# A change to a kernel

A Trainium2 kernel in Tile for eight cores. Each change is traced through the code before it is run; then its result is given, and at the end why.

## The reference

~~~python
import math
import jax, jax.numpy as jnp
from jax import lax
import numpy as np
D_MODEL = 2048
BATCH = 1
SEQ = 256
DEPTH = 1
GRID_W = 64
CTX_LEN = 256
CONV_WIDTH = D_MODEL // 2
CONV_TAPS = 3
N_DIFF_HEADS = 8
DIFF_HEAD_DIM = 64
ATTN_WIDTH = N_DIFF_HEADS * 2 * DIFF_HEAD_DIM
ROPE_THETA = 10000.0
AXIS_ROT = DIFF_HEAD_DIM // 2
Q_BLOCK = 128
RMS_EPS = 1e-6
QK_SCALE = DIFF_HEAD_DIM ** -0.5
A_OFF = 0
Q_OFF = A_OFF + 4 * CONV_WIDTH
K_OFF = Q_OFF + ATTN_WIDTH
V_OFF = K_OFF + ATTN_WIDTH
ZB_OFF = V_OFF + ATTN_WIDTH
G_OFF = ZB_OFF + ATTN_WIDTH
PROJ_COLS = G_OFF + 2 * D_MODEL
kernel_name = "hybrid_shortconv_diffattn_dit_block"
def _rms(x):
    xf = x.astype(jnp.float32)
    return (xf * lax.rsqrt(jnp.mean(xf * xf, axis=-1, keepdims=True) + RMS_EPS)).astype(x.dtype)
def _axial_rope_tables(n_tokens, dtype):
    rows = n_tokens // GRID_W
    row = jnp.repeat(jnp.arange(rows, dtype=jnp.float32), GRID_W)
    col = jnp.tile(jnp.arange(GRID_W, dtype=jnp.float32), rows)
    inv_freq = ROPE_THETA ** (-jnp.arange(0, AXIS_ROT, 2, dtype=jnp.float32) / AXIS_ROT)
    ang_r = row[:, None] * inv_freq
    ang_c = col[:, None] * inv_freq
    ang = jnp.concatenate([ang_r, ang_r, ang_c, ang_c], axis=-1)
    return jnp.cos(ang).astype(dtype), jnp.sin(ang).astype(dtype)
def _rotate_half(y):
    y1, y2 = jnp.split(y, 2, axis=-1)
    return jnp.concatenate([-y2, y1], axis=-1)
def _apply_axial_rope(t, cos, sin):
    tr, tc = jnp.split(t, 2, axis=-1)
    rot = jnp.concatenate([_rotate_half(tr), _rotate_half(tc)], axis=-1)
    return t * cos[:, None, None, :] + rot * sin[:, None, None, :]
def _heads_qk(t):
    return t.reshape(t.shape[0], t.shape[1], N_DIFF_HEADS, 2, DIFF_HEAD_DIM)
def _heads_v(t):
    return t.reshape(t.shape[0], t.shape[1], N_DIFF_HEADS, 2 * DIFF_HEAD_DIM)
def _diff_softmax_mix(q, k, v, lam):
    s = jnp.einsum("bqhcd,bkhcd->bchqk", q, k).astype(jnp.float32)
    p = jax.nn.softmax(s, axis=-1)
    a = p[:, 0] - lam * p[:, 1]
    return jnp.einsum("bhqk,bkhe->bqhe", a.astype(v.dtype), v)
def _latent_diff_attention(q, k_lat, v_lat, k_ctx, v_ctx, lam):
    b, s = q.shape[0], q.shape[1]
    k = jnp.concatenate([k_lat, k_ctx], axis=1)
    v = jnp.concatenate([v_lat, v_ctx], axis=1)
    n_blk = s // Q_BLOCK
    q_blocks = q.reshape(b, n_blk, Q_BLOCK, N_DIFF_HEADS, 2, DIFF_HEAD_DIM).transpose(1, 0, 2, 3, 4, 5)
    out = lax.map(lambda qb: _diff_softmax_mix(qb, k, v, lam), q_blocks)
    return out.transpose(1, 0, 2, 3, 4).reshape(b, s, N_DIFF_HEADS, 2 * DIFF_HEAD_DIM)
def _short_conv_branch(p_a, conv_w, w_out_a):
    xa, gb, gc, za = jnp.split(p_a, 4, axis=-1)
    u = gc * xa
    up = jnp.pad(u, ((0, 0), (1, 1), (0, 0)))
    y = conv_w[0] * up[:, :-2] + conv_w[1] * up[:, 1:-1] + conv_w[2] * up[:, 2:]
    return (gb * y * jax.nn.silu(za)) @ w_out_a
def _diff_attn_out(o, zb, subln_w, lam_init, w_out_b):
    o = _rms(o) * subln_w * (1.0 - lam_init)
    o = o.reshape(o.shape[0], o.shape[1], ATTN_WIDTH)
    return (o * jax.nn.silu(zb)) @ w_out_b
def _merge(y_a, y_b, p_g, w_o):
    g_a, g_b = jnp.split(jax.nn.sigmoid(p_g), 2, axis=-1)
    return (g_a * y_a + g_b * y_b) @ w_o
def setup_float32(seed: int = 0) -> dict:
    key = jax.random.key(0)
    ks = jax.random.split(key, 14)
    f32 = jnp.float32
    x = jax.random.normal(ks[0], (BATCH, SEQ, D_MODEL), f32)
    c = jax.random.normal(ks[1], (BATCH, D_MODEL), f32)
    ctx = jax.random.normal(ks[2], (BATCH, CTX_LEN, D_MODEL), f32)
    c_ctx = jax.random.normal(ks[3], (D_MODEL,), f32)
    w_ada = jax.random.normal(ks[4], (DEPTH, D_MODEL, 3 * D_MODEL), f32) * (0.5 * D_MODEL ** -0.5)
    b_ada = jax.random.normal(ks[5], (DEPTH, 3 * D_MODEL), f32) * 0.01
    w_in = jax.random.normal(ks[6], (DEPTH, D_MODEL, PROJ_COLS), f32) * (D_MODEL ** -0.5)
    conv_w = jax.random.normal(ks[7], (DEPTH, CONV_TAPS, CONV_WIDTH), f32) * (CONV_TAPS ** -0.5)
    diff_lambda = jax.random.normal(ks[8], (DEPTH, 4, DIFF_HEAD_DIM), f32) * 0.1
    subln_w = 1.0 + 0.01 * jax.random.normal(ks[9], (DEPTH, 2 * DIFF_HEAD_DIM), f32)
    w_out_a = jax.random.normal(ks[10], (DEPTH, CONV_WIDTH, D_MODEL), f32) * (CONV_WIDTH ** -0.5)
    w_out_b = jax.random.normal(ks[11], (DEPTH, ATTN_WIDTH, D_MODEL), f32) * (ATTN_WIDTH ** -0.5)
    w_o = jax.random.normal(ks[12], (DEPTH, D_MODEL, D_MODEL), f32) * (D_MODEL ** -0.5)
    final_norm_w = 1.0 + 0.01 * jax.random.normal(ks[13], (D_MODEL,), f32)
    return {"x": x, "c": c, "ctx": ctx, "c_ctx": c_ctx, "w_ada": w_ada, "b_ada": b_ada,
            "w_in": w_in, "conv_w": conv_w, "diff_lambda": diff_lambda, "subln_w": subln_w,
            "w_out_a": w_out_a, "w_out_b": w_out_b, "w_o": w_o, "final_norm_w": final_norm_w}
def reference_float32(x, c, ctx, c_ctx, w_ada, b_ada, w_in, conv_w, diff_lambda, subln_w,
              w_out_a, w_out_b, w_o, final_norm_w):
    cos, sin = _axial_rope_tables(x.shape[1], x.dtype)
    for l in range(DEPTH):
        lam_init = 0.8 - 0.6 * math.exp(-0.3 * l)
        dl = diff_lambda[l].astype(jnp.float32)
        lam = jnp.exp(jnp.sum(dl[0] * dl[1])) - jnp.exp(jnp.sum(dl[2] * dl[3])) + lam_init
        shift, scale, gate = jnp.split(jax.nn.silu(c) @ w_ada[l] + b_ada[l], 3, axis=-1)
        c_shift, c_scale, c_gate = jnp.split(jax.nn.silu(c_ctx) @ w_ada[l] + b_ada[l], 3, axis=-1)
        h = _rms(x) * (1.0 + scale[:, None]) + shift[:, None]
        hc = _rms(ctx) * (1.0 + c_scale) + c_shift
        if l + 1 < DEPTH:
            pc = hc @ w_in[l]
            q_c = _heads_qk(pc[..., Q_OFF:K_OFF]) * QK_SCALE
            k_c = _heads_qk(pc[..., K_OFF:V_OFF])
            v_c = _heads_v(pc[..., V_OFF:ZB_OFF])
            o_c = _diff_softmax_mix(q_c, k_c, v_c, lam)
            y_ac = _short_conv_branch(pc[..., A_OFF:Q_OFF], conv_w[l], w_out_a[l])
            y_bc = _diff_attn_out(o_c, pc[..., ZB_OFF:G_OFF], subln_w[l], lam_init, w_out_b[l])
            ctx_next = ctx + c_gate * _merge(y_ac, y_bc, pc[..., G_OFF:], w_o[l])
        else:
            pkv = hc @ w_in[l][:, K_OFF:ZB_OFF]
            k_c = _heads_qk(pkv[..., :ATTN_WIDTH])
            v_c = _heads_v(pkv[..., ATTN_WIDTH:])
            ctx_next = ctx
        p = h @ w_in[l]
        q = _apply_axial_rope(_heads_qk(p[..., Q_OFF:K_OFF]), cos, sin) * QK_SCALE
        k = _apply_axial_rope(_heads_qk(p[..., K_OFF:V_OFF]), cos, sin)
        v = _heads_v(p[..., V_OFF:ZB_OFF])
        o = _latent_diff_attention(q, k, v, k_c, v_c, lam)
        y_a = _short_conv_branch(p[..., A_OFF:Q_OFF], conv_w[l], w_out_a[l])
        y_b = _diff_attn_out(o, p[..., ZB_OFF:G_OFF], subln_w[l], lam_init, w_out_b[l])
        x = x + gate[:, None] * _merge(y_a, y_b, p[..., G_OFF:], w_o[l])
        ctx = ctx_next
    return _rms(x) * final_norm_w
_drawn_inputs = setup_float32
def setup_float32(seed=0):
    import zlib
    import numpy as np
    out = dict(_drawn_inputs(seed))
    spreads = {}
    factors = {'b_ada': 7.352, 'diff_lambda': 8.0, 'subln_w': 8.0, 'final_norm_w': 5.563}
    for name, (base, spread) in spreads.items():
        noise = np.random.default_rng([zlib.crc32(name.encode()), seed]).standard_normal(out[name].shape)
        drawn = base * np.exp(spread * noise) if base else spread * noise
        out[name] = __import__('jax').numpy.asarray(drawn.astype(out[name].dtype))
    for name, factor in factors.items():
        out[name] = (out[name] * factor).astype(out[name].dtype)
    return out
def setup_inputs():
    return {k: jnp.asarray(v).astype(jnp.bfloat16) for k, v in setup_float32(0).items()}
def reference(**inputs):
    out = reference_float32(**{k: v.astype(jnp.float32) for k, v in inputs.items()})
    return jax.tree.map(lambda v: v.astype(jnp.bfloat16), out)
~~~

## The kernel

This version passes the check below.

~~~python
import math
import numpy as np
import concourse.bass as bass
from concourse import mybir
from concourse.kernels.custom_comms.operand import DstId, remote_transfer
from concourse.libnrt import PhysicalAddress, get_dma_mask_from_physical, logical_to_physical_core_id
P = 128
D = 2048
KT = 16
T = 256
CW = 1024
Q_OFF = 4096
K_OFF = 5120
V_OFF = 6144
ZB_OFF = 7168
G_OFF = 8192
EPS = 1e-6
LAM_INIT = 0.8 - 0.6 * math.exp(0.0)
QK = 64 ** -0.5
LAG = 4
WARM = (10, 4, 10)
COLS = ("core_a", "core_b", "hbm")
def input_shard_spec():
    return {
        "x": (None, None, COLS),
        "ctx": (None, None, COLS),
        "conv_w": (None, None, COLS),
        "w_out_a": (None, None, COLS),
        "w_out_b": (None, None, COLS),
        "w_o": (None, None, COLS),
        "final_norm_w": (COLS,),
    }
def _tables():
    rows = T // 64
    inv = (10000.0 ** (-np.arange(0, 32, 2, dtype=np.float32) / 32)).astype(np.float32)
    inv = np.concatenate([inv, inv])[:, None]
    ar, ac = inv * np.arange(rows, dtype=np.float32), inv * np.arange(64, dtype=np.float32)
    parts = []
    for f in (np.cos, np.sin):
        by_row = np.concatenate([f(ar), np.ones_like(ar)], 0)
        by_col = np.concatenate([np.ones_like(ac), f(ac)], 0)
        parts += [np.tile(by_row, (2, 1)), np.tile(by_col, (2, 1))]
    rot = np.zeros((P, P), np.float32)
    for m in range(P):
        base, j = m // 32 * 32, m % 32
        if j < 16:
            rot[base + j + 16, m] = -1.0
        else:
            rot[base + j - 16, m] = 1.0
    return np.concatenate([*parts, rot], 1).astype(mybir.dt.np(mybir.dt.bfloat16))
def _peers(arm):
    node = arm.node_id_4 & 1
    base = arm.logical - arm.logical % 8
    return [logical_to_physical_core_id(base + r, node) for r in range(8)], arm.logical % 8
def _engines(src, dst, n, taken=0):
    free = get_dma_mask_from_physical(src, dst) & ~taken
    mine = [e for e in range(15, -1, -1) if free >> e & 1][:n]
    assert len(mine) == n
    return sum(1 << e for e in mine)
def kernel(tc, ins, outs):
    nc = tc.nc
    bf, f32, i32 = mybir.dt.bfloat16, mybir.dt.float32, mybir.dt.int32
    A = mybir.AluOpType
    F = mybir.ActivationFunctionType
    E = mybir.EngineType
    X = mybir.AxisListType.X
    out = outs[0]
    w_in, w_ada, w_o = ins["w_in"][0], ins["w_ada"][0], ins["w_o"][0]
    w_oa, w_ob = ins["w_out_a"][0], ins["w_out_b"][0]
    V, S, G, SY, TE = nc.vector, nc.scalar, nc.gpsimd, nc.sync, nc.tensor
    table = nc.inline_tensor(_tables(), name="rope_tab")
    with (
        tc.sbuf_pool(name="sb", bufs=1) as sb,
        tc.psum_pool(name="pmm", bufs=3) as pmm,
        tc.psum_pool(name="pst", bufs=3) as pst,
        tc.psum_pool(name="ptr", bufs=2) as ptr,
    ):
        def tl(name, shape, dt=bf, tag=None):
            return sb.tile(shape, dt, name=name, tag=tag or name)
        def mm_tile():
            return pmm.tile([P, 512], f32, name="mm")
        def st_tile():
            return pst.tile([P, 512], f32, name="st")
        def tr_tile():
            return ptr.tile([P, 1024], bf, name="tr")
        def after(i, *deps):
            for d in deps:
                tc.add_manual_dep(i.ins, d.ins.name, mybir.DependencyInfo(mybir.DependencyClass.Sync, mybir.DependencyReason.DATA),
                                  reason="order of exchanges")
        def rsqrt16(m, name, mid=None):
            a = tl(name + "_a", [P, 1], f32)
            y = tl(name + "_y", [P, 1], f32)
            V.tensor_scalar(y[:].bitcast(i32), m.bitcast(i32), -0.5, float(0x5F3759DF), A.mult, A.add)
            V.scalar_tensor_tensor(a[:], y[:], m, y[:], A.mult, A.mult)
            V.tensor_scalar(y[:], a[:], -3.0, y[:], A.add, A.mult)
            if mid:
                mid()
            V.scalar_tensor_tensor(a[:], y[:], m, y[:], A.mult, A.mult)
            V.tensor_scalar(y[:], a[:], -12.0, y[:], A.add, A.mult)
            return y
        bulk = []
        def load(dst, src):
            i = SY.dma_start(out=dst, in_=src)
            if len(bulk) >= LAG:
                after(i, bulk[-LAG])
            bulk.append(i)
            return i
        xc = tl("xc", [P, 2, 2, 256])
        cin = tl("cin", [P, 2, KT])
        NR = T // 64
        tab = tl("tab", [P, 2 * (NR + 64) + P])
        cs = [tl(n, [P, T]) for n in ("cosT", "sinT")]
        idt = tl("idt", [P, 256])
        ident, onesq = idt[:, 0:128], idt[:, 128:256]
        cosT, sinT, rot = cs[0][:], cs[1][:], tab[:, 2 * (NR + 64):]
        ones = onesq[0:1, :]
        first = SY.dma_start(out=xc[:, 0], in_=ins["x"][0].rearrange("(t p) c -> p t c", p=P))
        S.dma_start(out=xc[:, 1], in_=ins["ctx"][0].rearrange("(t p) c -> p t c", p=P))
        z_e = [tl(f"z_e{i}", [P, 8, 256]) for i in range(2)]
        S.dma_start(out=cin[:, 0], in_=ins["c"][0].rearrange("(p k) -> p k", p=P))
        G.dma_start(out=cin[:, 1], in_=ins["c_ctx"][:].rearrange("(p k) -> p k", p=P))
        b_r = tl("b_r", [1, 768])[:, :]
        cw = tl("cw", [P, 4])
        cst = tl("cst", [P, 8], f32)
        dl = tl("dl", [P, 256])
        fw = tl("fw", [P, 256])
        wada = tl("wada", [P, 3, KT, 256])
        wav = w_ada.rearrange("(p k) c -> p k c", p=P)
        def load_ada(s):
            off = (2048, 0, 4096)[s]
            for q in range(4):
                src = wav[:, 4 * q:4 * q + 4, bass.ds(pid * 256 + off, 256)]
                r = load(wada[:, s, 4 * q:4 * q + 4], src)
                if s == 1 and q == 0:
                    SY.dma_start(out=b_r.rearrange("o (s c) -> o s c", s=3),
                             in_=ins["b_ada"][:].rearrange("o (s c) -> o s c", s=3)[:, :, bass.ds(pid * 256, 256)])
        hold = []
        for arm in tc.SwitchCoreId([E.SP], n=256):
            at = 2048 + arm.logical % 8 * 256
            for q in range(4):
                bulk.append(SY.dma_start(out=wada[:, 0, 4 * q:4 * q + 4], in_=wav[:, 4 * q:4 * q + 4, at:at + 256]))
                tc.add_manual_dep(bulk[-1].ins, first.ins.name,
                                  mybir.DependencyInfo(mybir.DependencyClass.NoSync, mybir.DependencyReason.DATA), reason="order on SP")
        del bulk[:-4]
        pid = SY.partition_id()
        load_ada(1)
        wiv = w_in.rearrange("(k p) c -> p k c", p=P)
        par, pair = pid & 1, pid >> 1
        sec_off = [(Q_OFF, ZB_OFF), (K_OFF, V_OFF), (0, 1024), (2048, 3072)]
        wsec = []
        for i, (e, o) in enumerate(sec_off):
            w = tl(f"w_s{i}", [P, KT, 256])
            for q in range(4):
                if i < 2:
                    ks = slice(q % 2 * 8 + q // 2, q % 2 * 8 + 8, 2)
                    if (i, q) in ((0, 3), (1, 0)):
                        a = ks.start
                        hold.append(load(w[:, a:a + 4:2], wiv[:, a:a + 4:2, bass.ds(pair * 256 + par * (o - e) + e, 256)]))
                        bulk.pop()
                        ks = slice(a + 4, ks.stop, 2)
                else:
                    ks = slice(4 * q, 4 * q + 4)
                r = load(w[:, ks], wiv[:, ks, bass.ds(pair * 256 + par * (o - e) + e, 256)])
            wsec.append(w)
            if i == 1:
                after(SY.dma_start(out=tab[:], in_=table[:, :]), bulk[-1])
        wg = tl("wg", [P, 2, KT, 256])
        for s in range(2):
            for q in range(4):
                load(wg[:, s, 4 * q:4 * q + 4], wiv[:, 4 * q:4 * q + 4, bass.ds(pid * 256 + G_OFF + s * D, 256)])
            if s == 0:
                load_ada(2)
        wo = tl("wo", [P, KT, 256])
        for q in range(4):
            load(wo[:, 4 * q:4 * q + 4], w_o.rearrange("(k p) c -> p k c", p=P)[:, 4 * q:4 * q + 4])
        wout = tl("wout", [P, 2, 8, 256])
        for s, w in ((0, w_oa), (1, w_ob)):
            for q in range(2):
                r = load(wout[:, s, 4 * q:4 * q + 4], w.rearrange("(k p) c -> p k c", p=P)[:, 4 * q:4 * q + 4])
        hold.append(r)
        xres = xc[:, 0]
        ss_m = tl("ss_m", [P, 4], f32)
        ss_e = tl("ss_e", [P, 8, 4], f32)
        h_m = [[tl(f"h_m{w}{i}", [P, 256]) for i in range(2)] for w in range(2)]
        h_e = [[tl(f"h_e{w}{i}", [P, 8, 256]) for i in range(2)] for w in range(2)]
        e0 = tl("e0", [P, 2, 512])
        e1 = tl("e1", [P, 2, 256])
        e2 = tl("e2", [P, 2, 512])
        d0 = tl("d0", [P, 2, 512])
        d1 = tl("d1", [P, 2, 256])
        d2 = tl("d2", [P, 2, 512])
        ua_m = tl("ua_m", [P, T])
        ua_e = tl("ua_e", [P, 8, T])
        ub_m = [tl(f"ub_m{i}", [P, P]) for i in range(2)]
        ub_e = [tl(f"ub_e{i}", [P, 8, P]) for i in range(2)]
        m_m = [[tl(f"m_m{i}{j}", [P, P]) for j in range(2)] for i in range(2)]
        m_e = [[tl(f"m_e{i}{j}", [P, 8, P]) for j in range(2)] for i in range(2)]
        z_m = [tl(f"z_m{i}", [P, 256]) for i in range(2)]
        s_m = [tl(f"s_m{i}", [P, 2], f32) for i in range(2)]
        s_e = [tl(f"s_e{i}", [P, 8, 2], f32) for i in range(2)]
        shared = [ss_e, *h_e[0], *h_e[1], d0, d1, d2, ua_e, *ub_e, *m_e[0], *m_e[1], *z_e, *s_e]
        wz = tl("wz", [P, 384])
        tiny = tl("tiny", [P, 17], f32)
        V.memset(tiny[:], EPS / 16)
        eps16 = tiny[:, 1:17]
        V.memset(wz[:], 0.0)
        V.memset(onesq, 1.0)
        S.activation(tiny[:, 0:1], tiny[:, 0:1], F.Tanh)
        with (
            tc.collective(replica_groups=[list(range(8))], shared_outs=[t[:] for t in shared], sems=25) as cc,
            tc.manual_schedule(engines={E.PE, E.DVE, E.Activation, E.Pool}),
        ):
            sems = iter(cc.sems)
            def gather(dst, src):
                s = next(sems)
                inc = cc.remote_dma_broadcast_einops(dst, src, remote_sem=s, repeat="R p f -> S p R f")
                cc.wait_inc(s, inc, acquire=[dst])
            def pair_swap(dst, src, rest=None):
                s = next(sems)
                for arm in tc.SwitchCoreId([E.Pool], n=256):
                    phys, me = _peers(arm)
                    own, to = me % 2, phys[me ^ 1]
                    mask = _engines(arm.pa.phys, to, 16)
                    cc.remote_dma(dst[:, own], src[:, 1 - own], remote_sem=s, pid=PhysicalAddress.from_phys(to).pnc,
                                  routing_id=arm.pa.rid, dma_engine_mask=mask)
                    G.tensor_copy(dst[:, own], src[:, own])
                    if rest:
                        rest(me)
                cc.wait_inc(s, 16, acquire=[dst[:]])
            def to_rank0(*pairs, done=None):
                ss = [next(sems) for _ in pairs]
                for arm in tc.SwitchCoreId([E.Pool], n=256):
                    phys, me = _peers(arm)
                    mask = _engines(arm.pa.phys, phys[0], 8)
                    for s, (dst, src) in zip(ss, pairs):
                        cc.remote_dma(dst[:, me], src, remote_sem=s, pid=PhysicalAddress.from_phys(phys[0]).pnc,
                                      routing_id=arm.pa.rid, dma_engine_mask=mask, local_sem=done)
                    if me == 0:
                        for s, (dst, src) in zip(ss, pairs):
                            cc.wait_inc(s, 64, acquire=[dst])
            def warm(n):
                p = mm_tile() if n else None
                for i in range(n):
                    TE.matmul(p[:, 0:256], wz[:, 0:128], wz[:, 128:384], start=True, stop=True)
            G.affine_select(out=ident, in_=onesq, compare_op=A.is_equal, fill=0.0, base=0, pattern=[[-1, P]], channel_multiplier=1)
            for w in range(2):
                for t in range(2):
                    sq = tl(f"sq{w}{t}", [P, 256])
                    o = ss_m[:, 2 * w + t:2 * w + t + 1]
                    if w and t:
                        S.activation(sq[:], xc[:, w, t], F.Square, accum_out=o)
                    else:
                        V.scalar_tensor_tensor(sq[:], xc[:, w, t], 1.0, xc[:, w, t], A.mult, A.mult, accum_out=o)
            gather(ss_e[:], ss_m[:])
            th = tl("th_c", [P, 2, KT], f32)
            S.activation(th[:], cin[:], F.Tanh, scale=0.5)
            sc_f = tl("sc_f", [P, 2, KT], f32)
            V.scalar_tensor_tensor(sc_f[:], th[:], 1.0, cin[:], A.add, A.mult)
            sc = tl("sc", [P, KT, 2])
            V.tensor_scalar(sc[:].rearrange("p k c -> p c k"), sc_f[:], 0.5, None, A.mult)
            pa = [mm_tile(), st_tile()]
            mod_m = tl("mod_m", [P, 8], f32)
            def ada_out(s):
                return pa[s][:, 0:32].rearrange("p (t x) -> p t x", t=2)[:, :, 0:2]
            def ada_bias(s):
                for t in range(2):
                    TE.matmul(pa[s][:, 16 * t:16 * t + 16], b_r[:, (1 - s) * 256 + t * 128:(1 - s) * 256 + t * 128 + 128], ones[:, 0:16], start=False, stop=False)
            def ada_cols(s, ks):
                if ks[0] == 0:
                    TE.matmul(pa[s][:, 0:32], wz[:, 0:128], wz[:, 128:160], start=True, stop=False)
                for k in ks:
                    for t in range(2):
                        TE.matmul(pa[s][:, 16 * t:16 * t + 16], wada[:, s, k, t * 128:t * 128 + 128], sc[:, k, :].unsqueeze(1).broadcast_to([P, 8, 2]), start=False, stop=False)
                    if k == 7 and s == 1:
                        ada_bias(s)
                if ks[-1] == KT - 1 and s == 1:
                    TE.matmul(pa[s][:, 0:32], wz[:, 0:128], wz[:, 128:160], start=False, stop=True)
            warm(WARM[0])
            ada_cols(0, range(KT))
            warm(WARM[1])
            ms = tl("ms", [P, 4], f32)
            V.tensor_reduce(ms[:], ss_e[:].rearrange("p r c -> p c r"), X, A.add)
            V.tensor_scalar(ms[:], ms[:], 1.0 / D, EPS, A.mult, A.add)
            ry = tl("ry", [P, 4], f32)
            ra = tl("ra", [P, 4], f32)
            V.tensor_scalar(ry[:].bitcast(i32), ms[:].bitcast(i32), -0.5, float(0x5F3759DF), A.mult, A.add)
            for c in (-3.0, -12.0):
                V.tensor_tensor(ra[:], ry[:], ry[:], A.mult)
                V.tensor_tensor(ra[:], ra[:], ms[:], A.mult)
                V.scalar_tensor_tensor(ry[:], ra[:], c, ry[:], A.add, A.mult)
            xn = tl("xn", [P, 2, 2, 256])
            for w in range(2):
                for t in range(2):
                    V.tensor_scalar(xn[:, w, t], xc[:, w, t], ry[:, 2 * w + t:2 * w + t + 1], 1.0 / 16, A.mult, A.mult)
            ada_cols(1, range(4))
            ada_bias(0)
            TE.matmul(pa[0][:, 0:32], wz[:, 0:128], wz[:, 128:160], start=False, stop=True)
            V.tensor_scalar(mod_m[:, 0:4].rearrange("p (t w) -> p t w", t=2), ada_out(0), 1.0, None, A.add)
            ada_cols(1, range(4, 8))
            xT = []
            def transposed(w):
                pt = tr_tile()
                for i in range(2):
                    for t in range(2):
                        TE.transpose(pt[:, (i * 2 + t) * 128:(i * 2 + t + 1) * 128], xn[:, w, t, i * 128:(i + 1) * 128], ident)
                xT.append(pt)
            transposed(0)
            hs0 = tl("hs0", [P, 256], f32)
            V.tensor_scalar(hs0[:], xT[0][:, 0:256], mod_m[:, 0:1], None, A.mult)
            ada_cols(1, range(8, 12))
            transposed(1)
            ada_cols(1, range(12, KT))
            def modulate(w, i, eng):
                o, src = h_m[w][i][:], xT[w][:, i * 256:(i + 1) * 256]
                a, b = mod_m[:, i * 2 + w:i * 2 + w + 1], mod_m[:, 4 + i * 2 + w:4 + i * 2 + w + 1]
                if eng is S:
                    return S.activation(o, src, F.Identity, scale=a, bias=b)
                return V.tensor_scalar(o, src, a, b, A.mult, A.add)
            for i in range(2):
                hf = slice(i * 128, (i + 1) * 128)
                V.tensor_tensor(h_m[0][0][:, hf], hs0[:, hf], pa[1][:, 0:1].broadcast_to([P, 128]), A.add)
                gather(h_e[0][0][:, :, hf], h_m[0][0][:, hf])
            V.tensor_copy(mod_m[:, 4:8].rearrange("p (t w) -> p t w", t=2), ada_out(1))
            after(hold[0], modulate(0, 1, S))
            gather(h_e[0][1][:], h_m[0][1][:])
            for i in range(2):
                after(modulate(1, i, V), hold[1])
                gather(h_e[1][i][:], h_m[1][i][:])
            warm(WARM[2])
            def hk(w, k):
                return h_e[w][k % 2][:, k // 2]
            KO = [*range(0, KT, 2), *range(1, KT, 2)]
            def project(ws, t, w, o, mid=None):
                for k in KO:
                    if mid and k == KO[8]:
                        mid()
                    TE.matmul(o, ws[:, k, t * 128:(t + 1) * 128], hk(w, k), start=(k == KO[0]), stop=(k == KO[-1]))
            ps = [st_tile(), st_tile()]
            for k, lo, hi in [*((k, j, j + 128) for j in (0, 128) for k in KO[:8]), *((k, 0, 256) for k in KO[8:])]:
                for t in range(2):
                    TE.matmul(ps[t][:, lo:hi], wsec[0][:, k, t * 128:(t + 1) * 128], hk(0, k)[:, lo:hi],
                              start=(k == 0 and lo == 0), stop=(k == KO[-1]))
            for t in range(2):
                S.copy(e0[:, t, 0:256], ps[t][:, 0:256])
            ps = [mm_tile(), mm_tile()]
            for k in KO:
                for t in range(2):
                    TE.matmul(ps[t][:, 0:256], wsec[1][:, k, t * 128:(t + 1) * 128], hk(0, k), start=(k == KO[0]), stop=(k == KO[-1]))
            for t in range(2):
                S.copy(e0[:, t, 256:512], ps[t][:, 0:256])
            pair_swap(d0, e0)
            G.dma_start(out=dl[:], in_=ins["diff_lambda"].rearrange("l a b -> l (a b)").broadcast_to([P, 256]))
            G.dma_start(out=cw[:, 0:3], in_=ins["conv_w"][0].rearrange("t c -> c t"))
            G.dma_start(out=cw[:, 3:4], in_=ins["subln_w"][:, :].rearrange("o c -> c o"))
            for t in range(2):
                p = mm_tile()
                project(wsec[1], t, 1, p[:, 0:256])
                S.copy(e1[:, t], p[:, 0:256])
            def unsent(me):
                if me:
                    for t in (*z_e, *s_e):
                        G.memset(t[:], 0.0)
            pair_swap(d1, e1, unsent)
            q_r, k_r, zb, v_r, kc_r, vc_r = d0[:, 0, 0:256], d0[:, 0, 256:512], d0[:, 1, 0:256], d0[:, 1, 256:512], d1[:, 0], d1[:, 1]
            def sec_half(i, t, mid=None):
                p = mm_tile()
                for j, k in enumerate(KO):
                    TE.matmul(p[:, 0:256], wsec[i][:, k, t * 128:(t + 1) * 128], hk(0, k), start=(j == 0), stop=(j == KT - 1))
                    if mid and j == 7:
                        mid()
                S.copy(e2[:, t, (i - 2) * 256:(i - 1) * 256], p[:, 0:256])
            qk = {}
            tzb = tl("tzb", [P, 256])
            szb = tl("szb", [P, 256])
            vv = tl("vv", [P, 4, 128])
            def rope_v():
                for i, o in enumerate((cosT, sinT)):
                    f = tab[:, i * (NR + 64):(i + 1) * (NR + 64)]
                    V.tensor_tensor(o.rearrange("p (r c) -> p r c", r=NR), f[:, 0:NR].unsqueeze(2).broadcast_to([P, NR, 64]),
                                    f[:, NR:].unsqueeze(1).broadcast_to([P, NR, 64]), A.mult)
                parts = []
                pr = mm_tile()
                for j, (n, src, f) in enumerate((("k", k_r, 1.0), ("q", q_r, QK))):
                    TE.matmul(pr[:, j * 256:j * 256 + 256], rot, src, start=True, stop=True)
                    t1 = tl(n + "_t1", [P, 256])
                    V.scalar_tensor_tensor(t1[:], src, f, cosT, A.mult, A.mult)
                    parts.append((n, t1, pr[:, j * 256:j * 256 + 256], f))
                for n, t1, pj, f in parts:
                    t2 = tl(n + "_t2", [P, 256])
                    o = tl(n + "_o", [P, 256])
                    V.scalar_tensor_tensor(t2[:], pj, f, sinT, A.mult, A.mult)
                    V.tensor_tensor(o[:], t1[:], t2[:], A.add)
                    qk[n] = o
                S.activation(tzb[:], zb, F.Tanh, scale=0.5)
                value(0, v_r)
            def value(w, src):
                pt = tr_tile()
                for i in range(2):
                    TE.transpose(pt[:, i * 128:(i + 1) * 128], src[:, i * 128:(i + 1) * 128], ident)
                S.copy(vv[:, 2 * w:2 * w + 2].rearrange("p a b -> p (a b)"), pt[:, 0:256])
            sec_half(2, 0, rope_v)
            sec_half(2, 1)
            sm = tl("sm", [P, 2, 2], f32)
            nm = tl("nm", [P, 2, 2], f32)
            prob = tl("prob", [P, 2, 2, 512])
            def scores(qt, c):
                st = mm_tile() if qt and c else st_tile()
                lo, hi = c * 64, (c + 1) * 64
                qs = qk["q"][lo:hi, qt * 128:(qt + 1) * 128]
                for j, ks in enumerate((qk["k"], kc_r)):
                    TE.matmul(st[:, 256 * j:256 * j + 256], qs, ks[lo:hi, :], start=True, stop=True)
                return st
            def soft(qt, c, st):
                V.tensor_reduce(nm[:, qt, c:c + 1], st[:], X, A.max, negate=True)
                S.activation(prob[:, qt, c], st[:], F.Exp, bias=nm[:, qt, c:c + 1], accum_out=sm[:, qt, c:c + 1])
            def combine(qt):
                rc = tl(f"rc{qt}", [P, 2], f32)
                V.reciprocal(rc[:], sm[:, qt])
                V.tensor_scalar(rc[:, 1:2], rc[:, 1:2], lam[:], None, A.mult)
                b = tl(f"pb{qt}", [P, 512])
                V.tensor_scalar(b[:], prob[:, qt, 1], rc[:, 1:2], None, A.mult)
                a = tl(f"pa{qt}", [P, 512])
                V.scalar_tensor_tensor(a[:], prob[:, qt, 0], rc[:, 0:1], b[:], A.mult, A.subtract)
                return a
            def mixT(qt, a):
                pt = tr_tile()
                for i in range(4):
                    TE.transpose(pt[:, i * 128:(i + 1) * 128], a[:, i * 128:(i + 1) * 128], ident)
                aT = tl(f"aT{qt}", [P, 512])
                V.tensor_copy(aT[:], pt[:, 0:512])
                return aT
            def mixO(qt, aT):
                po = mm_tile()
                for i in range(4):
                    TE.matmul(po[:, 0:128], aT[:, i * 128:(i + 1) * 128], vv[:, i], start=(i == 0), stop=(i == 3))
                so = tl(f"so{qt}", [P, 2], f32)
                oj = tl(f"oj{qt}", [P, 128])
                S.activation(oj[:], po[:, 0:128], F.Square, accum_out=so[:, 0:1])
                of = tl(f"of{qt}", [P, 128], f32)
                S.copy(of[:], po[:, 0:128])
                return of, so
            def subln(qt, of, so, mid=None):
                V.tensor_scalar(so[:, 1:2], so[:, 0:1], 1.0 / 128, EPS, A.mult, A.add)
                y = rsqrt16(so[:, 1:2], f"so{qt}", mid)
                on = tl(f"on{qt}", [P, 128])
                V.tensor_scalar(on[:], of[:], y[:], 1.0 / 16, A.mult, A.mult)
                return on
            def ub(qt, on):
                pt = tr_tile()
                TE.transpose(pt[:, 0:128], on[:], ident)
                V.scalar_tensor_tensor(ub_m[qt][:], pt[:, 0:128], cst[:, 4:5], szb[:, qt * 128:(qt + 1) * 128], A.mult, A.mult)
                gather(ub_e[qt][:], ub_m[qt][:])
            tg = [tl(f"tg{s}", [P, 2, 256]) for s in range(2)]
            def gate_proj(s, ct, mid=None):
                p = mm_tile()
                project(wg[:, s], ct, 0, p[:, 0:256], mid)
                S.activation(tg[s][:, ct], p[:, 0:256], F.Tanh, scale=0.5)
            s00, s01 = scores(0, 0), scores(0, 1)
            soft(0, 0, s00)
            soft(0, 1, s01)
            V.tensor_scalar(cst[:, 0:3], cw[:, 0:3], 0.5, None, A.mult)
            V.tensor_scalar(cst[:, 4:5], cw[:, 3:4], 0.5 * (1.0 - LAM_INIT), None, A.mult)
            dls = tl("dls", [P, 4], f32)
            dlj = tl("dlj", [P, 64], f32)
            V.scalar_tensor_tensor(dlj[:], dl[:, 0:64], 1.0, dl[:, 64:128], A.mult, A.mult, accum_out=dls[:, 0:1])
            V.scalar_tensor_tensor(dlj[:], dl[:, 128:192], 1.0, dl[:, 192:256], A.mult, A.mult, accum_out=dls[:, 1:2])
            S.activation(dls[:, 2:4], dls[:, 0:2], F.Exp)
            s10, s11 = scores(1, 0), scores(1, 1)
            soft(1, 0, s10)
            soft(1, 1, s11)
            lam = tl("lam", [P, 1], f32)
            V.tensor_scalar(lam[:], dls[:, 2:3], dls[:, 3:4], LAM_INIT, A.subtract, A.add)
            value(1, vc_r)
            a0 = combine(0)
            sec_half(3, 0)
            sec_half(3, 1)
            a1 = combine(1)
            V.scalar_tensor_tensor(szb[:], tzb[:], 1.0, zb, A.add, A.mult)
            pair_swap(d2, e2)
            xa, gc, gb, za = d2[:, 0, 0:256], d2[:, 0, 256:512], d2[:, 1, 0:256], d2[:, 1, 256:512]
            u = tl("u", [P, 258])
            G.memset(u[:, 0:1], 0.0)
            G.memset(u[:, 257:258], 0.0)
            cy = tl("cy", [P, 256], f32)
            tza = tl("tza", [P, 256])
            sza = tl("sza", [P, 256])
            G.tensor_tensor(u[:, 1:257], xa, gc, A.mult)
            taps = [tl(f"tap{i}", [P, 256], f32) for i in range(3)]
            G.tensor_tensor(sza[:], gb, za, A.mult)
            gate_proj(0, 0)
            S.activation(tza[:], za, F.Tanh, scale=0.5)
            aT0 = mixT(0, a0)
            pgc = mm_tile()
            for k in range(KT):
                j = k % 4 * 32
                TE.matmul(pgc[j:j + 32, 0:256], sc[:, k, 0:1].broadcast_to([P, 32]), wada[:, 2, k], start=(k < 4), stop=(k >= KT - 4))
                if k < 4:
                    TE.matmul(pgc[j:j + 32, 2 * j:2 * j + 64], ones[:, 0:32], b_r[:, 512 + 2 * j:576 + 2 * j], start=False, stop=False)
            g_hi = tl("g_hi", [P, 256])
            g_lo = tl("g_lo", [P, 256])
            S.copy(g_hi[:], pgc[:, 0:256])
            V.tensor_tensor(g_lo[:], pgc[:, 0:256], g_hi[:], A.subtract)
            of0 = mixO(0, aT0)
            for i in range(3):
                S.activation(taps[i][:], u[:, i:i + 256], F.Copy, scale=cst[:, i:i + 1])
            G.tensor_tensor(cy[:], taps[0][:], taps[1][:], A.add)
            G.tensor_tensor(cy[:], cy[:], taps[2][:], A.add)
            aT1 = mixT(1, a1)
            V.scalar_tensor_tensor(sza[:], tza[:], 1.0, sza[:], A.add, A.mult)
            on0 = subln(0, *of0)
            V.tensor_tensor(ua_m[:], cy[:], sza[:], A.mult)
            gather(ua_e[:], ua_m[:])
            gate_proj(0, 1)
            of1 = mixO(1, aT1)
            on1 = subln(1, *of1)
            gate_proj(1, 0, lambda: ub(0, on0))
            pgb = mm_tile()
            TE.matmul(pgb[:, 0:256], onesq, g_hi[:], start=True, stop=False)
            TE.matmul(pgb[:, 0:256], onesq, g_lo[:], start=False, stop=True)
            gate = tl("gate", [P, 256])
            S.activation(gate[:], pgb[:, 0:256], F.Copy, scale=0.5 / 32)
            def fold(*qs):
                for q in qs:
                    V.tensor_tensor(wo[:, 4 * q:4 * q + 4], wo[:, 4 * q:4 * q + 4],
                                    gate[:].unsqueeze(1).broadcast_to([P, 4, 256]), A.mult)
            fold(0)
            gate_proj(1, 1, lambda: ub(1, on1))
            fold(1, 2, 3)
            G.dma_start(out=fw[:], in_=ins["final_norm_w"][:].unsqueeze(0).broadcast_to([P, 256]))
            S.activation(tiny[:, 0:1], tg[1][:, 1, 0:1], F.Sqrt, scale=0.0)
            def out_proj(s, tt, ct):
                src = (ua_e[:, :, tt * 128:(tt + 1) * 128], ub_e[tt][:])[s]
                p = mm_tile()
                for k in range(8):
                    TE.matmul(p[:, 0:128], wout[:, s, k, ct * 128:(ct + 1) * 128], src[:, k], start=(k == 0), stop=(k == 7))
                m = tl(f"mg{s}{tt}{ct}", [P, P], f32)
                V.scalar_tensor_tensor(m[:], tg[s][:, ct, tt * 128:(tt + 1) * 128], 1.0, p[:, 0:128], A.add, A.mult)
                return m
            ma = {}
            for s, tt, ct in ((0, 0, 0), (0, 0, 1), (0, 1, 0), (1, 0, 0), (0, 1, 1), (1, 0, 1), (1, 1, 0), (1, 1, 1)):
                m = out_proj(s, tt, ct)
                if s == 0:
                    ma[tt, ct] = m
                else:
                    V.tensor_tensor(m_m[tt][ct][:], ma[tt, ct][:], m[:], A.add)
                    gather(m_e[tt][ct][:], m_m[tt][ct][:])
            zs = [tl(f"zs{tt}", [P, 19], f32) for tt in range(2)]
            def mean(tt):
                V.scalar_tensor_tensor(zs[tt][:, 3:19], s_e[tt][:].rearrange("p r o -> p (r o)"), 1.0 / D, eps16, A.mult, A.add,
                                       accum_out=zs[tt][:, 0:1])
                S.activation(zs[tt][:, 1:2], zs[tt][:, 0:1], F.Sqrt)
                V.reciprocal(zs[tt][:, 2:3], zs[tt][:, 1:2])
            sent = [next(sems) for _ in range(3)]
            halves = [(tt, ct) for tt in range(2) for ct in range(2)]
            zp = [st_tile(), st_tile(), mm_tile(), mm_tile()]
            for p, (tt, h) in zip(zp, halves):
                TE.matmul(p[:, 0:P], ident, xres[:, tt, h * P:(h + 1) * P], start=True, stop=False)
            def z_part(p, tt, h, ct):
                for r in range(8):
                    TE.matmul(p[:, 0:P], m_e[tt][ct][:, r], wo[:, 2 * r + ct, h * P:(h + 1) * P], start=False, stop=(ct == 1 and r == 7))
            for p, (tt, h) in zip(zp, halves):
                cs = slice(h * P, (h + 1) * P)
                if tt == 0 and h == 0:
                    z_part(p, tt, h, 0)
                    z_part(zp[1], tt, 1, 0)
                elif tt:
                    z_part(p, tt, h, 0)
                z_part(p, tt, h, 1)
                zj = tl(f"zj{tt}{h}", [P, P], f32)
                if h:
                    S.activation(zj[:], p[:, 0:P], F.Square, accum_out=s_m[tt][:, h:h + 1])
                V.tensor_tensor(z_m[tt][:, cs], p[:, 0:P], fw[:, cs], A.mult)
                if not h:
                    S.activation(zj[:], p[:, 0:P], F.Square, accum_out=s_m[tt][:, h:h + 1])
                zz, ss = (z_e[tt][:, :, cs], z_m[tt][:, cs]), (s_e[tt][:], s_m[tt][:])
                if tt and h:
                    to_rank0(ss, zz)
                elif tt:
                    to_rank0(zz, done=sent[1])
                    mean(0)
                elif h:
                    to_rank0(ss, zz, done=sent[0])
                else:
                    to_rank0(zz, done=sent[2])
            for tt in range(2):
                if tt:
                    mean(1)
                fo = tl(f"fo{tt}", [P, 8, 256], tag=f"w_s{tt}")
                for lo, hi, q in (((0, 2, SY), (2, 4, SY), (4, 8, SY)), ((0, 3, SY), (3, 8, SY)))[tt]:
                    if tt == 0 and lo == 4:
                        S.activation(fo[:, lo:hi], z_e[0][:, lo:hi], F.Copy, scale=zs[0][:, 2:3])
                    else:
                        V.tensor_scalar(fo[:, lo:hi], z_e[tt][:, lo:hi], zs[tt][:, 2:3], None, A.mult)
                    last = q.dma_start(out=out[0, tt * 128:(tt + 1) * 128, lo * 256:hi * 256],
                                       in_=fo[:, lo:hi].rearrange("p r c -> p (r c)"))
            cc.wait_inc(sent[0], 16, acquire_for_writing=[s_m[0][:], z_m[0][:]], block_collective=True)
            cc.wait_inc(sent[2], 8, acquire_for_writing=[z_m[0][:]], block_collective=True)
            cc.wait_inc(sent[1], 8, acquire_for_writing=[z_m[1][:]], block_collective=True)
            n = SY.keepalive_nop([SY.lower_ap(t[:]) for t in (*shared, wo, wout, wg, cin, idt, xc)])
            tc.add_manual_dep(n.ins, last.ins.name, mybir.DependencyInfo(mybir.DependencyClass.NoSync, mybir.DependencyReason.DATA),
                              reason="order on SP")
~~~

## The check

Each version is built for the chip and then run in the instruction-level simulator with its race detector on. The run must end, and the outputs must be finite and agree with the reference within bounds. A version can fail by a data race, a semaphore race, a deadlock, NaN or inf, wrong values, a read of memory that it has not written, or a refusal by the build. The simulator fills memory that was never written with NaN and refuses most reads of bytes that still belong to an earlier tile. Tile gives a tile its slot at its first write; tiles of one tag take their slots in the order in which the code first writes them, while other ready work may be reordered; a deadlock over slots is found when the kernel is built.

## Change 1, to the kernel above

~~~diff
--- before.py
+++ after.py
@@ -113,13 +113,13 @@
         idt = tl("idt", [P, 256])
         ident, onesq = idt[:, 0:128], idt[:, 128:256]
         cosT, sinT, rot = cs[0][:], cs[1][:], tab[:, 2 * (NR + 64):]
-        ones = onesq[0:1, :]
         first = SY.dma_start(out=xc[:, 0], in_=ins["x"][0].rearrange("(t p) c -> p t c", p=P))
         S.dma_start(out=xc[:, 1], in_=ins["ctx"][0].rearrange("(t p) c -> p t c", p=P))
         z_e = [tl(f"z_e{i}", [P, 8, 256]) for i in range(2)]
         S.dma_start(out=cin[:, 0], in_=ins["c"][0].rearrange("(p k) -> p k", p=P))
         G.dma_start(out=cin[:, 1], in_=ins["c_ctx"][:].rearrange("(p k) -> p k", p=P))
-        b_r = tl("b_r", [1, 768])[:, :]
+        b_r = tl("b_r", [P, 768])
+        V.memset(b_r[:], 0.0)
         cw = tl("cw", [P, 4])
         cst = tl("cst", [P, 8], f32)
         dl = tl("dl", [P, 256])
@@ -132,7 +132,7 @@
                 src = wav[:, 4 * q:4 * q + 4, bass.ds(pid * 256 + off, 256)]
                 r = load(wada[:, s, 4 * q:4 * q + 4], src)
                 if s == 1 and q == 0:
-                    SY.dma_start(out=b_r.rearrange("o (s c) -> o s c", s=3),
+                    SY.dma_start(out=b_r[0:1, :].rearrange("o (s c) -> o s c", s=3),
                              in_=ins["b_ada"][:].rearrange("o (s c) -> o s c", s=3)[:, :, bass.ds(pid * 256, 256)])
         hold = []
         for arm in tc.SwitchCoreId([E.SP], n=256):
@@ -264,7 +264,7 @@
                 return pa[s][:, 0:32].rearrange("p (t x) -> p t x", t=2)[:, :, 0:2]
             def ada_bias(s):
                 for t in range(2):
-                    TE.matmul(pa[s][:, 16 * t:16 * t + 16], b_r[:, (1 - s) * 256 + t * 128:(1 - s) * 256 + t * 128 + 128], ones[:, 0:16], start=False, stop=False)
+                    TE.matmul(pa[s][:, 16 * t:16 * t + 16], b_r[:, (1 - s) * 256 + t * 128:(1 - s) * 256 + t * 128 + 128], onesq[:, 0:16], start=False, stop=False)
             def ada_cols(s, ks):
                 if ks[0] == 0:
                     TE.matmul(pa[s][:, 0:32], wz[:, 0:128], wz[:, 128:160], start=True, stop=False)
@@ -495,7 +495,7 @@
                 j = k % 4 * 32
                 TE.matmul(pgc[j:j + 32, 0:256], sc[:, k, 0:1].broadcast_to([P, 32]), wada[:, 2, k], start=(k < 4), stop=(k >= KT - 4))
                 if k < 4:
-                    TE.matmul(pgc[j:j + 32, 2 * j:2 * j + 64], ones[:, 0:32], b_r[:, 512 + 2 * j:576 + 2 * j], start=False, stop=False)
+                    TE.matmul(pgc[j:j + 32, 2 * j:2 * j + 64], onesq[:, 0:32], b_r[:, 512 + 2 * j:576 + 2 * j], start=False, stop=False)
             g_hi = tl("g_hi", [P, 256])
             g_lo = tl("g_lo", [P, 256])
             S.copy(g_hi[:], pgc[:, 0:256])
~~~

### Trace

1. Hunks in order.
- Hunk 1: `ones = onesq[0:1, :]` is removed. `b_r` goes from a view of a `[1, 768]` bf16 tile to a `[P, 768]` tile in pool `sb`, tag `b_r`. `V.memset(b_r[:], 0.0)` is added.
- Hunk 2: the `b_ada` DMA on SP now writes `b_r[0:1, :]` viewed as `o s c`, s=3.
- Hunk 3: `ada_bias` uses `onesq[:, 0:16]` as moving operand, and the stationary `b_r` slice now has 128 partitions. The output is `pa[s][:, 16t:16t+16]`.
- Hunk 4: the gate bias matmul uses `onesq[:, 0:32]` as stationary and a 128-partition `b_r` slice as moving. The output is `pgc[j:j+32, 2j:2j+64]`.

2. Removed name. `ones` had two users, in `ada_bias` and in the `pgc` loop. Hunks 3 and 4 replace both. The removed line issued no instruction, so no wait leaves with it.

3. Space. 768 × 2 B = 1536 B per partition, before and after. A one-partition tile already reserves its bytes on all 128 partitions, so the pool does not grow.

4. Who writes `b_r` before the first read? The memset covers partitions 0–127, columns 0–767. The DMA then writes partition 0, columns 0–767: three runs of 256 from `b_ada` at `s*2048 + pid*256`. Without the memset, rows 1–127 would be read unwritten by the matmuls; `V.memset(b_r[:], 0.0)` writes them all.

5. Can the memset land after the DMA and wipe the bias? Both write partition 0. The memset is traced right after `tl("b_r", ...)`. The DMA is traced later, in `load_ada(1)` at `s == 1 and q == 0`. Both lie outside `tc.manual_schedule`, and outside the arms of `tc.SwitchCoreId([E.SP])`: `load_ada(1)` follows `pid = SY.partition_id()`. Tile tracks write-after-write on one tile, so the DMA waits on the memset's completion. The race is ordered.

6. Does that new wait close a cycle? SP waits on DVE. The memset reads nothing, and `b_r` is the only tile of its tag with `bufs=1`, so its slot needs no release. Its DVE neighbours are `V.memset(tiny[:], EPS / 16)`, `V.memset(wz[:], 0.0)` and `V.memset(onesq, 1.0)`, all without inputs. DVE work that needs SP's data (`sq` from `xc`) is traced later, and `first` is issued before the `b_ada` DMA. The memset depends on nothing from SP, so the wait is met.

7. The memset is legal: a bf16 SBUF destination from partition 0, 1536 B, a whole number of words. `b_r[0:1, :]` is an access pattern of shape [1, 768], the shape that `rearrange` took before; the later dims step 256 and 1 elements and end at column 767, inside the row.

8. `ada_bias` by hand. The Trainium skill, TensorE: Matmul & The Clock Gate, gives a matmul as `lhsT.T @ rhs`.
- s=0, t=0: columns 256:384 (scale), s=0, t=1: 384:512. This matches `wada[:, 0]` loaded from offset 2048.
- s=1: columns 0:128 and 128:256 (shift).
- lhsT is [128, 128], rhs is [128, 16], both from partition 0, both bf16. out[m, n] = Σ_k b_r[k, m]·1 = b_r[0, m] plus 127 zeros, exact in fp32.
- `onesq` is fully written by `V.memset(onesq, 1.0)` over all 128 partitions of `idt[:, 128:256]`.
- Flags are unchanged: `start=True` on the `wz` matmul over columns 0:32, then `start=False`. The bias accumulates as before.

9. The `pgc` loop by hand.
- k=0: j=0, out partitions 0:32, columns 0:64, `b_r` columns 512:576.
- k=1: j=32, columns 64:128, `b_r` 576:640.
- k=2: j=64, columns 128:192, `b_r` 640:704.
- k=3: j=96, columns 192:256, `b_r` 704:768, the last column of the tile.
- lhsT is [128, 32], rhs [128, 64], out [32, 64]; each row gets b_r[0, n].
Does a neighbouring `start=True` clear these bits? The Trainium skill, PSUM — Partial Sum Buffer, says the first matmul of a group clears only the quadrants it writes, and groups in different quadrants are independent. Each k<4 writes its own quadrant, and its bias matmul follows onto set bits. The sum through `onesq` in `pgb` counts each bias column 32 times, and `scale=0.5 / 32` divides that out.

10. Tiling and banks. The same page warns that different row tiles writing one bank collide. The new bias matmul has K=128 from partition 0, the same row span as `sc[:, k, 0:1].broadcast_to([P, 32])` just before it, with M=32 and the same output start j. No second row tile enters the bank, and the column tile equals the output's start partition.

11. Lifetimes. `b_r` is read last in the `pgc` loop, and its tag is not reused. `idt` gains wider reads only; its sole later write, `G.affine_select(out=ident, ...)`, touches columns 0:128, disjoint from `onesq`.

12. Weighing. No certain fault was found. The riskiest new accesses are the 128-partition reads of `b_r` and the double write of partition 0. `V.memset(b_r[:], 0.0)` closes the first, and its place before the DMA in trace order closes the second. The arithmetic is unchanged, so the version is expected to pass.

Verdict before the run: it passes the check (chance of passing: 93 in 100).

### Result

The version passed the check.

## Why change 1 passed

A near version gave wrong values:

~~~text
AssertionError: relative error 2.346908e-01 > 2e-2
assert 0.2346908471241021 < 0.02
~~~

From that version to this one:

~~~diff
--- before.py
+++ after.py
@@ -120,4 +120,5 @@
         G.dma_start(out=cin[:, 1], in_=ins["c_ctx"][:].rearrange("(p k) -> p k", p=P))
         b_r = tl("b_r", [P, 768])
+        V.memset(b_r[:], 0.0)
         cw = tl("cw", [P, 4])
         cst = tl("cst", [P, 8], f32)
@@ -205,5 +206,4 @@
         V.memset(wz[:], 0.0)
         V.memset(onesq, 1.0)
-        V.memset(b_r[:], 0.0)
         S.activation(tiny[:, 0:1], tiny[:, 0:1], F.Tanh)
         with (
~~~

The riskiest place is partition 0 of `b_r`, which now has two writers: `V.memset(b_r[:], 0.0)` and the DMA `SY.dma_start(out=b_r[0:1, :].rearrange(...))` inside `load_ada(1)`. The deciding rule comes from the code: Tile orders two overlapping writes to one tile as they are traced, so the write traced last stays.

In this version the memset stands directly after `tl("b_r", [P, 768])`, before `load_ada(1)`. The DMA waits for it, row 0 ends as the three 256-column runs of `b_ada`, and rows 1–127 stay zero. The 128-row contractions with `onesq[:, 0:16]` and `onesq[:, 0:32]` then add `b_r[0, m]` plus 127 zeros, the same bias as before.

The near version had the same memset after `V.memset(onesq, 1.0)`, which is traced after `load_ada(1)`. There the memset waits for the DMA and overwrites row 0, so `b_r` is zero throughout. Shift, scale and gate lose `b_ada`, which the inputs scale by 7.352. The two writes are still ordered and every byte is written, so neither a race nor NaN is reported; the values are finite and off: "relative error 2.346908e-01 > 2e-2". The message names no tile, but the place of that memset is the only difference between the two versions.

The pass is a simulator result; a run on the chip is not run.

The trace in hindsight. Step 5 decided it: it asked whether the memset could land after the DMA and wipe the bias, and closed the question by trace order, the memset before `load_ada(1)`. The near version, with the order reversed, shows that wipe as wrong values. The result settles that the new wait of SP on DVE in step 6 closes no cycle, and that the build accepts the 128-partition operands of steps 8 to 10. The read of unwritten rows that step 4 expects without any memset is not run.

To carry over. When a change zero-fills a tile that a DMA then fills in part, check that the memset is traced before the DMA. Tile keeps the trace order of overlapping writes to one tile, so a memset traced later erases the loaded rows and gives wrong values with no race reported.
